# A change to a kernel

A Trainium2 kernel in raw Bass. Each change is traced through the code before it is run; then its result is given, and at the end why.

## The inputs

From the reference program:

~~~python
D_MODEL = 1024
BATCH = 1
SEQ = 128
DEPTH = 2
DEC_BATCH = 1
DEC_SEQ = 256
PAST_LEN = 128
GRID_W = 64
HEAD_DIM = 64
NA_HEADS = 4
NA_WIDTH = NA_HEADS * HEAD_DIM
NA_WIN_ROWS = 8
NA_WIN_COLS = 16
NA_QBLK_COLS = 16
NA_KBLK_COLS = NA_QBLK_COLS + NA_WIN_COLS
SC_WIDTH = 256
DA_HEADS = 4
DA_DIM = 64
DA_QK_WIDTH = 2 * DA_HEADS * DA_DIM
DA_V_WIDTH = DA_HEADS * 2 * DA_DIM
MIX_WIDTH = NA_WIDTH + SC_WIDTH + DA_V_WIDTH
IN_WIDTH = 3 * NA_WIDTH + 3 * SC_WIDTH + 2 * DA_QK_WIDTH + DA_V_WIDTH
IN_SPLITS = (NA_WIDTH, 2 * NA_WIDTH, 3 * NA_WIDTH,
             3 * NA_WIDTH + SC_WIDTH, 3 * NA_WIDTH + 2 * SC_WIDTH, 3 * NA_WIDTH + 3 * SC_WIDTH,
             3 * NA_WIDTH + 3 * SC_WIDTH + DA_QK_WIDTH, 3 * NA_WIDTH + 3 * SC_WIDTH + 2 * DA_QK_WIDTH)
QBLK = 128
ROPE_BASE = 10000.0
N_EXPERTS = 16
N_EXPERT_GROUPS = 4
EXPERTS_PER_GROUP = N_EXPERTS // N_EXPERT_GROUPS
TOP_K = 2
D_EXPERT = 256
DEEPNORM_ALPHA = (2 * DEPTH) ** 0.25
LN_EPS = 1e-5
def setup_inputs(seed: int = 0) -> dict:
    key = jax.random.key(seed)
    def nrm(i, shape, std):
        return jax.random.normal(jax.random.fold_in(key, i), shape, jnp.float32) * std
    D = D_MODEL
    return {
        "x_prompt": nrm(0, (BATCH, SEQ, D), 1.0),
        "x_sample": nrm(1, (DEC_BATCH, DEC_SEQ, D), 1.0),
        "cache_na_k": nrm(2, (DEC_BATCH, DEPTH, PAST_LEN, NA_HEADS, HEAD_DIM), 1.0),
        "cache_na_v": nrm(3, (DEC_BATCH, DEPTH, PAST_LEN, NA_HEADS, HEAD_DIM), 1.0),
        "cache_da_k": nrm(4, (DEC_BATCH, DEPTH, PAST_LEN, 2 * DA_HEADS, DA_DIM), 1.0),
        "cache_da_v": nrm(5, (DEC_BATCH, DEPTH, PAST_LEN, DA_HEADS, 2 * DA_DIM), 1.0),
        "c": nrm(6, (DEC_BATCH, D), 1.0),
        "c_ctx": nrm(7, (D,), 1.0),
        "w_mod": nrm(8, (DEPTH, D, 6 * D), 0.5 * D ** -0.5),
        "b_mod": nrm(9, (DEPTH, 6 * D), 0.02),
        "w_in": nrm(10, (DEPTH, D, IN_WIDTH), D ** -0.5),
        "na_rel_bias": nrm(11, (DEPTH, NA_HEADS, 2 * NA_WIN_ROWS - 1, 2 * NA_WIN_COLS - 1), 0.1),
        "sc_conv_w": nrm(12, (DEPTH, 3, SC_WIDTH), 3 ** -0.5),
        "sc_conv_b": nrm(13, (DEPTH, SC_WIDTH), 0.02),
        "da_lambda": nrm(14, (DEPTH, 4, DA_DIM), 0.1),
        "da_norm_g": 1.0 + nrm(15, (DEPTH, 2 * DA_DIM), 0.02),
        "w_out": nrm(16, (DEPTH, MIX_WIDTH, D), DEEPNORM_BETA * MIX_WIDTH ** -0.5),
        "ln1_g": 1.0 + nrm(17, (DEPTH, D), 0.02),
        "ln1_b": nrm(18, (DEPTH, D), 0.02),
        "w_router": nrm(19, (D, N_EXPERTS), D ** -0.5),
        "b_router": nrm(20, (N_EXPERTS,), 0.01),
        "moe_w1": nrm(21, (DEPTH, N_EXPERTS, D, D_EXPERT), D ** -0.5),
        "moe_w3": nrm(22, (DEPTH, N_EXPERTS, D, D_EXPERT), D ** -0.5),
        "moe_w2": nrm(23, (DEPTH, N_EXPERTS, D_EXPERT, D), DEEPNORM_BETA * D_EXPERT ** -0.5),
        "ln2_g": 1.0 + nrm(24, (DEPTH, D), 0.02),
        "ln2_b": nrm(25, (DEPTH, D), 0.02),
    }
def setup_inputs(seed=0):
    import zlib
    import numpy as np
    out = dict(_drawn_inputs(seed))
    spreads = {}
    factors = {'cache_na_k': 7.546,
     'cache_na_v': 6.631,
     'na_rel_bias': 64.0,
     'sc_conv_b': 30.94,
     'da_lambda': 4.216,
     'da_norm_g': 28.77,
     'b_router': 2.704}
    for name, (base, spread) in spreads.items():
        noise = np.random.default_rng([zlib.crc32(name.encode()), seed]).standard_normal(out[name].shape)
        drawn = base * np.exp(spread * noise) if base else spread * noise
        out[name] = __import__('jax').numpy.asarray(drawn.astype(out[name].dtype))
    for name, factor in factors.items():
        out[name] = (out[name] * factor).astype(out[name].dtype)
    return out
~~~

## The kernel

This version passes the check below. Parts that the changes do not touch are left out, as marked.

~~~python
from contextlib import ExitStack
import numpy as np
import concourse.bass as bass
from concourse import mybir
ALU = mybir.AluOpType
ACT = mybir.ActivationFunctionType
AX = mybir.AxisListType
F32 = mybir.dt.float32
BF16 = mybir.dt.bfloat16
U32 = mybir.dt.uint32
P = 128
D = 1024
KC = D // P
DEPTH = 2
TILES = 3
T = TILES * P
LAT = 2 * P
GRID_W = 64
DA_HEADS = 4
NA_HEADS = 4
DH = 64
E = 16
GROUPS = 4
DE = 256
HALF = 64
# ... lines 26 to 31 stand in the diff
EPS = 1e-5
MASKED = -1.0e30
RING = 8
# ... lines 35 to 41 stand in the diff
          ("dav", 0), ("dav", 1), ("nav", 0), ("scc", 0), ("scx", 0), ("scb", 0)]
PIECE_COL = {"naq": 0, "nak": 256, "nav": 512, "scb": 768, "scc": 1024, "scx": 1280,
             "daq": 1536, "dak": 2048, "dav": 2560}
V_COL = {"dav": 0, "nav": 512}
(C_ID, C_SWAP, C_COS, C_SIN, C_MASK, C_UTRI, C_IOTA, C_LT4, C_NUM, C_TOK, C_LT16, C_PREV, C_ROWS, C_HALF) = (
    0, 128, 256, 512, 768, 1476, 1604, 832, 848, 880, 888, 1144, 1400, 1416)
N_KEPT = 1476
N_CONST = 1732
SLOT_BANK = {"A": 0, "B": 2, "C": 4, "D": 6, "E": 7}
# ... lines 51 to 58 left out
    for piece, half in PIECES:
# ... lines 60 to 92 left out
def hybrid_step_kernel(nc, walls, experts_in, x_in, cond_in, cache_in, bias_in, conv_in, lam_in, lamc_in, gain_in,
# ... lines 94 to 99 left out
    with ExitStack() as ctx:
        def sb(name, shape, dt=F32):
            return ctx.enter_context(nc.sbuf_tensor(name, shape, dt))
        def sem(name):
            return ctx.enter_context(nc.semaphore(name))
        big = sb("big", [P, RING * ITEM + 2 * TILES * D + 4608])
        ring = big[:, 0:RING * ITEM].rearrange("p (s n) -> p s n", s=RING)
        expert_w = big[:, 0:BUFS * EXPERT]
# ... lines 108 to 121 left out
        wide = sb("wide", [P, 1280])
# ... lines 123 to 125 left out
        const = sb("const", [P, N_KEPT])
        constb = sb("constb", [P, 4 * P + 8], BF16)
# ... lines 128 to 134 left out
        condv = sb("condv", [P, 2, KC])
# ... lines 136 to 141 left out
        st = sb("st", [P, 24])
# ... lines 143 to 145 left out
        msr = sb("msr", [P, 4, TILES])
# ... lines 147 to 149 left out
        half = sb("half", [P, 4])
        rt = sb("rt", [P, 16, TILES * E])
# ... lines 152 to 164 stand in the diff
        swap = const[:, C_SWAP:C_SWAP + P]
        cos_t = const[:, C_COS:C_COS + LAT]
        sin_t = const[:, C_SIN:C_SIN + LAT]
        utri, ones, iota, tok = (constb[:, 0:P], constb[:, P:2 * P], constb[:, 2 * P:3 * P],
                                 constb[:, 3 * P:3 * P + 6])
# ... lines 170 to 179 left out
        hidT = shared[:, 3328:3584]
        silu = shared[:, 3584:3840]
        fetched = [shared[:, 1024 * i:1024 * i + 1024] for i in range(6)]
        arrived = [sem(f"arrived{s}") for s in range(RING)]
        ring_free = sem("ring_free")
# ... lines 185 to 191 stand in the diff
        constb_ready = sem("constb_ready")
        lam_dot, lam_exp = sem("lam_dot"), sem("lam_exp")
        stats_ready, rstd_ready, xn_ready = sem("stats_ready"), sem("rstd_ready"), sem("xn_ready")
        gained = sem("gained")
        mrow_ready, mod_stored = sem("mrow_ready"), sem("mod_stored")
        mod1_full, mod1_biased, mod1_ready = sem("mod1_full"), sem("mod1_biased"), sem("mod1_ready")
        gate1_in, mod2_in, gate2_in = sem("gate1_in"), sem("mod2_in"), sem("gate2_in")
        roped = sem("roped")
        kout_ready, state_out = sem("kout_ready"), sem("state_out")
        bias_ready = sem("bias_ready")
        max_ready, prob_ready, av_done = sem("max_ready"), sem("prob_ready"), sem("av_done")
        ms_ready, rms_ready, on_ready, mix_sc = sem("ms_ready"), sem("rms_ready"), sem("on_ready"), sem("mix_sc")
        h2_ready, h2_stored = sem("h2_ready"), sem("h2_stored")
# ... lines 205 to 211 stand in the diff
                             "down_full", "yo_ready", "yo_stored"))
        filled = sem("filled")
        silu_step = sem("silu_step")
        pick_in = [sem(f"pick_in{i}") for i in range(6)]
        x_out = sem("x_out")
        def bank(name, n=1):
            b = SLOT_BANK[plan[name][0]]
            return psum[:, b:b + n, :] if n > 1 else psum[:, b, :]
        def claim(eng, L, name):
            slot, turn = plan[name]
            eng.wait_ge(free[slot], L * turns[slot] + turn + 1)
# ... lines 223 to 227 left out
        def read_out(ins, name):
            ins.then_inc(free[plan[name][0]], 1)
        def await_read(eng, L, name):
            slot, turn = plan[name]
            eng.wait_ge(free[slot], L * turns[slot] + turn + 2)
        def before_last(L):
            return L.with_bounds(min_val=0, max_val=DEPTH - 2)
        def chain(eng, done):
            at = [0]
# ... lines 237 to 239 left out
            def link(ins):
                at[0] += 1
                ins.then_inc(done, 1)
                eng.wait_ge(done, at[0])
            return restart, link
        ps_mod1 = psum[:, 7, 480:512].rearrange("p (v k c) -> p v k c", v=2, c=2)
        psA, psB, psC, psD = (psum[:, 0:2, :].rearrange("p a b -> p (a b)"), psum[:, 2, :],
                              psum[:, 4:6, :].rearrange("p a b -> p (a b)"), psum[:, 6, :])
        passed = {e: sem(f"passed_{e}") for e in ("sp", "pe", "act", "pool")}
        def stop_here(eng, name):
            eng.sem_inc(passed[name], 1)
        block = ctx.enter_context(nc.Block())
        @block.sync
        def _(sp):
# ... lines 254 to 260 stand in the diff
                        sp.wait_ge(s, L * 16)
                    stop_here(sp, "sp")
                def fill(L, turn):
                    for s in range(RING):
                        sp.wait_ge(ring_free, L * ITEMS + turn * RING + (s + 1))
                        sp.dma_start(ring[:, s, :], walls[(L * ITEMS + RING) + turn * RING + s]).then_inc(arrived[s], 16)
                with sp.Fori(0, NEXT0 // RING) as turn:
                    fill(L, turn)
                with sp.If(L < DEPTH - 1):
                    fill(before_last(L), NEXT0 // RING)
                sp.wait_ge(table_ready, L + 1)
                stop_here(sp, "sp")
                active = sp.value_load(tabu[0:1, T_ACTIVE:T_ACTIVE + 1], min_val=1, max_val=E)
# ... lines 274 to 287 stand in the diff
                pe.wait_ge(arrived[j % RING], (L * (ITEMS // RING) + (j // RING + 2)) * 16)
                return ring[:, j % RING, :]
            def transposes(name, n, src):
                out = bank(name, 2).rearrange("p a b -> p (a b)") if n > 4 else bank(name)
# ... lines 292 to 294 left out
            def mod_vector(L, v):
                w = [item(L, MODS0 + 4 * (v - 2) + g).rearrange("p (k n) -> p k n", k=KC) for g in range(4)]
                claim(pe, L, ("mod", v))
                for k in range(KC):
                    for g in range(4):
                        ins = pe.matmul(bank(("mod", v))[32 * g:32 * g + 32, 0:256], condT[:, k, :],
                                        w[g][:, k, :], start=(k == 0), stop=(k == KC - 1),
                                        skip_group_check=True)
                        if k == KC - 1:
                            ins.then_inc(ring_free, 1)
                pe.drain().then_inc(full[plan[("mod", v)][0]], 1)
            def first_mods(items):
                for v in range(2):
                    for n in range(4):
                        w = items(4 * v + n).rearrange("p (c k n) -> p c k n", c=2, k=KC)
                        for c in range(2):
                            for k in range(KC):
                                ins = pe.matmul(ps_mod1[:, v, 2 * n + c, :], w[:, c, k, :], condT[:, k, 0:2],
                                                start=(k == 0), stop=(k == KC - 1), skip_group_check=True)
                        ins.then_inc(ring_free, 1)
                pe.drain().then_inc(mod1_full, 1)
            def first_item(j):
                pe.wait_ge(arrived[j], 16)
                return ring[:, j, :]
            def rope(L, c):
                await_read(pe, L, ("proj", c))
                claim(pe, L, ("rope", c))
                src = kT[:, c, :] if c < 4 else qT[:, c - 4, :]
# ... lines 323 to 354 left out
            def attend(L, i):
# ... lines 356 to 364 left out
                for kc in range(n):
                    v = values(kind, h, t, kc)
                    p = probT[:, i % 2, kc, :]
                    if kind == "da":
                        ins = pe.matmul(bank(name)[:, t * P:(t + 1) * P], p, v, start=(kc == 0), stop=(kc == n - 1),
                                        skip_group_check=True)
                    else:
                        r = slice(DH * (h % 2), DH * (h % 2) + DH)
                        ins = pe.matmul(bank(name)[r, t * P:(t + 1) * P], v, p, start=(kc == 0), stop=(kc == n - 1),
                                        skip_group_check=True)
                ins.then_inc(av_done, 1)
                if t == 2:
                    pe.drain().then_inc(full[plan[name][0]], 1)
            def out_proj(L, t):
# ... lines 379 to 393 left out
                if t == 2:
                    pe.drain().then_inc(full[plan[name][0]], 1)
                else:
                    produced(ins, name)
            def router(L, t):
                pe.wait_ge(h2_ready, 3 * L + t + 1)
                claim(pe, L, ("h2T", t))
                transposes(("h2T", t), KC, lambda k: h2[:, t, :].rearrange("p (a k) -> p a k", k=KC)[:, :, k])
                await_read(pe, L, ("h2T", t))
                claim(pe, L, ("logit", t))
                for k in range(KC):
# ... lines 405 to 418 stand in the diff
                        ins = pe.matmul(psD[HALF * h:HALF * h + HALF, :],
                                        xT[:, k * P + HALF * h:k * P + HALF * h + HALF],
# ... lines 421 to 448 stand in the diff
                transposes("cacheT", 6, lambda c: cache[:, c * P:(c + 1) * P])
                for t in range(TILES):
                    pe.wait_ge(xn_ready, 12 * L + t + 1)
                    claim(pe, L, ("hT", t))
                    transposes(("hT", t), KC, lambda k: xn[:, t, :].rearrange("p (a k) -> p a k", k=KC)[:, :, k])
# ... lines 454 to 456 left out
                for n, (piece, half_n) in enumerate(PIECES):
                    w = item(L, W_IN0 + n).rearrange("p (k n) -> p k n", k=KC)
                    jobs = TILES if piece in V_COL else 2
                    for j in range(jobs):
# ... lines 461 to 469 left out
                        if j == jobs - 1:
                            ins.then_inc(ring_free, 1)
                            pe.drain().then_inc(full[plan[name][0]], 1)
# ... lines 473 to 509 left out
                for t in range(TILES):
                    for s in range(t + 1):
                        pe.matmul(place[:, t * E:(t + 1) * E], ones if s < t else utri, maskb[:, s * E:(s + 1) * E],
                                  start=(s == 0), stop=(s == t), skip_group_check=True)
                for t in range(TILES):
                    ins = pe.matmul(place[:, TILES * E:TILES * E + E], ones, maskb[:, t * E:(t + 1) * E],
                                    start=(t == 0), stop=(t == TILES - 1), skip_group_check=True)
                produced(ins, "place")
# ... lines 518 to 541 stand in the diff
            copy = ACT.Copy
            def normalise(L, n, src, dst):
# ... lines 544 to 558 stand in the diff
            act.sem_inc(yo_stored, 16)
            act.sem_inc(state_out, 16)
            with act.Fori(0, DEPTH) as L:
                restart()
                for t in range(TILES):
                    normalise(L, t, x[:, t, :], xn[:, t, :])
                    if t == 0:
                        await_product(act, L, "cacheT")
                        read_out(act.activation(kT[:, :, 384:512],
# ... lines 568 to 593 left out
                def exps(i):
# ... lines 595 to 600 left out
                    for m in range(n):
                        src = bank(("score", i), 2)[:, m, 0:nk]
# ... lines 603 to 667 left out
                logit_exps(2)
                act.wait_ge(table_ready, L + 1)
# ... lines 670 to 691 stand in the diff
                act.wait_ge(gained, 6 * (DEPTH - 1) + 3 + t + 2)
                act.dma_start(y_prompt if t == 0 else y_sample[(t - 1) * P:t * P, :], x[:, t, :]).then_inc(x_out, 16)
            act.wait_ge(x_out, 48)
            act.wait_ge(state_out, 64 * DEPTH + 16)
        @block.vector
        def _(dve):
            restart, link = chain(dve, dve_done)
            tt, ts, stt = dve.tensor_tensor, dve.tensor_scalar, dve.scalar_tensor_tensor
# ... lines 700 to 704 left out
            def mod_out(L, v):
# ... lines 706 to 708 left out
                await_product(dve, L, name)
                link(tt(mrow[:, v - 2, :], bank(name)[:, 0:256], mrow[:, v - 2, :], ALU.add))
# ... lines 711 to 732 stand in the diff
                for c in range(2):
                    ins = tt(modT[:, c, :, :], ps_mod1[:, :, :, c], b, ALU.add)
                ins.then_inc(mod1_biased, 1)
                dve.wait_ge(mod1_biased, layer + 1)
                ts(modT[:, :, 1, :], modT[:, :, 1, :], 1.0, None, ALU.add).then_inc(mod1_ready, 1)
            dve.wait_ge(x_in_s, 48)
            with dve.Fori(0, DEPTH) as L:
# ... lines 740 to 743 left out
                dve.wait_ge(layer_in_s, (L + 1) * 16 * 6)
                link(tt(wide[:, 0:128].rearrange("p (a b) -> p a b", a=2), lamv[:, 0:3:2, :], lamv[:, 1:4:2, :], ALU.mult))
                for a in range(2):
                    dve.tensor_reduce(lams[:, a:a + 1], wide[:, 64 * a:64 * a + 64], AX.X, ALU.add).then_inc(lam_dot, 1)
# ... lines 748 to 758 left out
                for c in range(8):
                    name = ("rope", c)
                    await_product(dve, L, name)
                    src = (kT[:, c, :] if c < 4 else qT[:, c - 4, :])[:, P:P + LAT]
# ... lines 763 to 765 left out
                    tt(src, src, wide[:, 0:LAT], ALU.add).then_inc(roped, 1)
# ... lines 767 to 787 left out
                def probabilities(i):
# ... lines 789 to 798 left out
                    else:
                        link(dve.reciprocal(r[:, 0:1], rsum[:, i % 3, 0:1]))
                        ts(p[:, 0, :], p[:, 0, :], r[:, 0:1], None, ALU.mult).then_inc(prob_ready, 1)
                def head_norm(h):
# ... lines 803 to 805 left out
                    ts(msr[:, 1, :], msr[:, 0, :], 1.0 / P, EPS, ALU.mult, ALU.add).then_inc(ms_ready, 1)
                def head_scale(h):
                    dve.wait_ge(rms_ready, 4 * L + h + 1)
# ... lines 809 to 813 left out
                    dve.sem_inc(on_ready, 1)
                def conv(c):
# ... lines 816 to 822 left out
                    dve.sem_inc(mix_sc, 1)
# ... lines 824 to 842 left out
                def gain_bias(t):
                    link(tt(x[:, t, :], x[:, t, :], ln_b[:, 0, :], ALU.mult))
                    link(tt(x[:, t, :], x[:, t, :], ln_b[:, 1, :], ALU.add))
                    dve.sem_inc(gained, 1)
# ... lines 847 to 913 left out
                def rows(ap, n):
                    return ap.rearrange("p (u e) -> p u e", u=1).broadcast_to([P, n, E])
                def cols(ap, n):
                    return ap.rearrange("p (e u) -> p e u", u=1).broadcast_to([P, ap.shape[1], n])
                def grid(b, n, m):
                    return pair[:, b, 0:n * m].rearrange("p (a b) -> p a b", a=n)
                lt16 = const[:, C_LT16:C_LT16 + E * E].rearrange("p (a b) -> p a b", a=E)
                prev = const[:, C_PREV:C_PREV + E * E].rearrange("p (a b) -> p a b", a=E)
                num = const[:, C_NUM:C_NUM + 32]
                halves, rank, by_rank, base, bases = (rt[:, 11, 0:16], rt[:, 11, 16:32], rt[:, 11, 32:48],
# ... lines 924 to 930 left out
                link(tt(grid(0, E, E), grid(0, E, E), grid(1, E, E), ALU.add))
                link(dve.tensor_reduce(rank, grid(0, E, E), AX.X, ALU.add))
                link(tt(grid(1, E, E), rows(rank, E), cols(num[:, 0:E], E), ALU.is_equal))
                link(tt(grid(0, E, E), grid(1, E, E), rows(halves, E), ALU.mult))
# ... lines 935 to 940 stand in the diff
                link(dve.tensor_reduce(rt[:, 12, 32:48], grid(0, E, E), AX.X, ALU.add))
                link(tt(v16(0).rearrange("p (t e) -> p t e", t=TILES), rows(rt[:, 12, 32:48], TILES),
# ... lines 943 to 962 left out
                link(tt(pair[:, 0, 0:6 * (BLOCKS - 1)].rearrange("p (c b) -> p c b", c=6), cols(st[:, 8:14], BLOCKS - 1),
                        const[:, C_ROWS:C_ROWS + BLOCKS - 1].rearrange("p (u b) -> p u b", u=1)
                        .broadcast_to([P, 6, BLOCKS - 1]), ALU.is_ge))
                link(dve.tensor_reduce(st[:, 14:20], pair[:, 0, 0:6 * (BLOCKS - 1)].rearrange("p (c b) -> p c b", c=6),
                                       AX.X, ALU.add))
                link(stt(st[:, 8:14], st[:, 14:20], -float(P), st[:, 8:14], ALU.mult, ALU.add))
# ... lines 969 to 998 stand in the diff
                    i = j + first
                    dve.wait_ge(up_exp, i + 1)
                    ts(silu, silu, 1.0, None, ALU.add).then_inc(silu_step, 1)
# ... lines 1002 to 1004 left out
                    tt(silu, silu, psD[:, 0:DE], ALU.mult).then_inc(silu_step, 1)
                    dve.wait_ge(silu_step, i * 3 + 3)
                    dve.wait_ge(hidT_full, i)
                    tt(hid, silu, psD[:, DE:2 * DE], ALU.mult).then_inc(hid_ready, 1)
# ... lines 1009 to 1031 left out
        def _(pool):
# ... lines 1033 to 1040 left out
            def layer_loads(l):
                pool.dma_start(cache[:, :], cache_in[l]).then_inc(layer_in_s, 16)
                pool.dma_start(convp[:, :, :], conv_in[l]).then_inc(layer_in_s, 16)
                pool.dma_start(lamv[:, :, :], lam_in[l].partition_broadcast(P)).then_inc(layer_in_s, 16)
                pool.dma_start(lamc[:, :], lamc_in[l].partition_broadcast(P)).then_inc(layer_in_s, 16)
                pool.dma_start(gain[:, :], gain_in[l].partition_broadcast(P)).then_inc(layer_in_s, 16)
                pool.dma_start(bias[:, :, :, :], bias_in[l]).then_inc(layer_in_s, 16)
# ... lines 1048 to 1054 stand in the diff
                restart()
                pool.wait_ge(gained, 6 * L + 1)
# ... lines 1057 to 1059 left out
                    rstd(L, t)
                pool.wait_ge(layer_in_s, (L + 1) * 16 * 6)
# ... lines 1062 to 1075 stand in the diff
                pool.wait_ge(av_done, N_STEPS * (L + 1))
                stop_here(pool, "pool")
                pool.dma_start(mod2_b[:, :, :, :], mod_d[:, 1:3, :].partition_broadcast(P)).then_inc(mod2_in, 16)
# ... lines 1079 to 1084 left out
                pool.wait_ge(h2_stored, 16 * 3 * (L + 1))
                await_read(pool, L, "index")
                pool.wait_ge(table_ready, L + 1)
# ... lines 1088 to 1101 stand in the diff
                    for a in range(2):
                        pool.indirect_dma_start(fetched[2 * t + a], None, moe_d[:, :],
                                                bass.IndirectOffsetOnAxis(ridx[:, a, t:t + 1], 0))\
# ... lines 1105 to 1111 stand in the diff
                    rstd(L, 9 + t)
def _constants():
# ... lines 1114 to 1142 left out
def _experts(w1, w3, w2):
    up = np.concatenate([w1.reshape(DEPTH, E, P, KC, DE), w3.reshape(DEPTH, E, P, KC, DE)], axis=4)
    down = w2.reshape(DEPTH, E, 2, P, D).transpose(0, 1, 3, 2, 4)
    return np.concatenate([up.reshape(DEPTH, E, P, -1), down.reshape(DEPTH, E, P, -1)], axis=3).reshape(DEPTH * E, P, EXPERT)
def _weights(w_mod, w_in, w_out):
    walls = np.empty((DEPTH * ITEMS, P, ITEM), np.float32)
    for l in range(DEPTH):
        at = RING + l * ITEMS
# ... lines 1151 to 1158 left out
        for n, (piece, half) in enumerate(PIECES):
# ... lines 1160 to 1181 left out
    ins = {
        "weights": _weights(a(w_mod), a(w_in), a(w_out)),
        "experts": _experts(a(moe_w1), a(moe_w3), a(moe_w2)),
        "x": np.concatenate([a(x_prompt)[0], a(x_sample)[0]]).reshape(TILES, P, D),
        "cond": np.stack([a(c_ctx), a(c)[0]]).reshape(2, P, KC).transpose(1, 0, 2),
        "cache": cache,
# ... lines 1188 to 1199 left out
    ins = {k: np.ascontiguousarray(v) for k, v in ins.items()}
# ... lines 1201 to 1210 left out
~~~

## The check

Each version is built for the chip and then run in the instruction-level simulator with its race detector on. The run must end, and the outputs must be finite and agree with the reference within bounds. A version can fail by a data race, a semaphore race, a deadlock, NaN or inf, wrong values, a read of memory that it has not written, or a refusal by the build. The simulator fills memory that was never written with NaN and refuses most reads of bytes that still belong to an earlier tile.

## Change 1, to the kernel above

~~~diff
--- before.py
+++ after.py
@@ -26,6 +26,7 @@
 PAIRS = E // 2
 BLOCKS = (2 * T // HALF + E - 1 + T // HALF) // 2
 EXPERT = 6144
+UP = 4096
 BUFS = 4
 SCALE = DH ** -0.5
 ALPHA = (2 * DEPTH) ** 0.25
@@ -35,7 +36,9 @@
 ITEM = 2048
 N_MOD = 6
 W_IN0, MODS0, W_OUT0, NEXT0, ITEMS = 0, 12, 28, 32, 40
-T_FIRST, T_LAST, T_ACTIVE, T_COUNT, T_START, T_BLOCKS, T_WHO = 0, 1, 2, 3, 4, 12, 20
+T_FIRST, T_ACTIVE, T_COUNT, T_START, T_LAST, T_NONE, T_BLOCKS, T_WHO = 0, 1, 2, 3, 11, 12, 13, 21
+STAGES = PAIRS + 1
+COLS = BLOCKS + 1
 KCH = {"dak": 0, "nak": 4}
 QCH = {"daq": 0, "naq": 4, "scc": 6, "scx": 8, "scb": 10}
 PIECES = [("dak", 0), ("dak", 1), ("daq", 0), ("daq", 1), ("nak", 0), ("naq", 0),
@@ -152,13 +155,13 @@
         pair = wide[:, 0:1024].rearrange("p (b n) -> p b n", b=2)
         sel = v_sb[:, :, :].rearrange("p a b -> p (a b)").bitcast(BF16)[:, 0:2 * TILES * P]\
             .rearrange("p (c s) -> p c s", c=2 * TILES)
-        where = sb("where", [P, 2 * TILES, 2, BLOCKS], BF16)
+        where = sb("where", [P, 2 * TILES, 2, COLS], BF16)
         maskb = sb("maskb", [P, TILES * E], BF16)
-        gidx = sb("gidx", [P, BLOCKS], U32)
+        gidx = sb("gidx", [P, COLS], U32)
         gcol = sb("gcol", [P, 1], U32)
         ridx = sb("ridx", [P, 2, TILES], U32)
-        tab = sb("tab", [P, 36])
-        tabu = sb("tabu", [P, 36], U32)
+        tab = sb("tab", [P, 37])
+        tabu = sb("tabu", [P, 37], U32)
         gates = sb("gates", [P, 2, TILES])
         psum = ctx.enter_context(nc.psum_tensor("psum", [P, 8, 512], F32))
         ident = const[:, C_ID:C_ID + P]
@@ -185,7 +188,7 @@
         full = {s: sem(f"full_{s}") for s in SLOT_BANK}
         free = {s: sem(f"free_{s}") for s in SLOT_BANK}
         dve_done, act_done, pool_done = sem("dve_done"), sem("act_done"), sem("pool_done")
-        const_in_s, x_in_s, layer_in_s = sem("const_in"), sem("x_in"), sem("layer_in")
+        cond_in_s, const_in_s, x_in_s, layer_in_s = sem("cond_in"), sem("const_in"), sem("x_in"), sem("layer_in")
         bmod_in_s = sem("bmod_in")
         ln_in_s = sem("ln_in")
         cond_exp, cond_ready = sem("cond_exp"), sem("cond_ready")
@@ -205,7 +208,8 @@
         mask_ready, sel_ready, sidx_ready = sem("mask_ready"), sem("sel_ready"), sem("sidx_ready")
         table_ready = sem("table_ready")
         pair_done = sem("pair_done")
-        expert_in = [sem(f"expert_in{q}") for q in range(BUFS)]
+        up_in = [sem(f"up_in{q}") for q in range(BUFS)]
+        down_in = [sem(f"down_in{q}") for q in range(BUFS)]
         xg_in, gcol_ready = sem("xg_in"), sem("gcol_ready")
         xT_full, xT_ready, up_full, up_exp, hid_ready, hidT_full, hidT_ready, down_full, yo_ready, yo_stored = (
             sem(n) for n in ("xT_full", "xT_ready", "up_full", "up_exp", "hid_ready", "hidT_full", "hidT_ready",
@@ -254,7 +258,7 @@
             for s in range(RING):
                 sp.dma_start(ring[:, s, :], walls[s]).then_inc(arrived[s], 16)
             with sp.Fori(0, DEPTH) as L:
-                sp.wait_ge(pair_done, L * PAIRS + 1)
+                sp.wait_ge(pair_done, L * STAGES + 1)
                 stop_here(sp, "sp")
                 with sp.If(L > 0):
                     for s in pick_in:
@@ -274,14 +278,17 @@
                 for r in range(E):
                     q = r % BUFS
                     if r >= BUFS:
-                        sp.wait_ge(pair_done, L * PAIRS + ((r - BUFS) // 2 + 2))
+                        sp.wait_ge(pair_done, L * STAGES + ((r - BUFS) // 2 + 3))
                         stop_here(sp, "sp")
                     with sp.If(active > r - r % 2):
                         who = sp.value_load(tabu[0:1, T_WHO + r:T_WHO + r + 1], min_val=0, max_val=E - 1)
-                        sp.dma_start(expert_w[:, q * EXPERT:(q + 1) * EXPERT], experts_in[L * E + who])\
-                            .then_inc(expert_in[q], 16)
+                        sp.dma_start(expert_w[:, q * EXPERT:q * EXPERT + UP], experts_in[L * E + who, :, 0:UP])\
+                            .then_inc(up_in[q], 16)
+                        sp.dma_start(expert_w[:, q * EXPERT + UP:(q + 1) * EXPERT], experts_in[L * E + who, :, UP:EXPERT])\
+                            .then_inc(down_in[q], 16)
                     with sp.Else():
-                        sp.sem_inc(expert_in[q], 16)
+                        sp.sem_inc(up_in[q], 16)
+                        sp.sem_inc(down_in[q], 16)
         @block.tensor
         def _(pe):
             def item(L, j):
@@ -405,14 +412,15 @@
                     ins = pe.matmul(bank(("logit", t))[:, 0:E], hT[:, k, t * P:(t + 1) * P], routw[:, k, :],
                                     start=(k == 0), stop=(k == KC - 1))
                 produced(ins, ("logit", t))
-            def expert_block(i, w):
-                pe.wait_ge(xg_in, i * 16)
-                pe.wait_ge(xT_ready, i)
+            def tokens_T(L, i):
+                pe.wait_ge(xg_in, (i + L) * 16)
+                pe.wait_ge(xT_ready, i + L)
                 for k in range(KC):
                     ins = pe.transpose(psA[:, k * P:(k + 1) * P],
                                        xg.rearrange("p (a k) -> p a k", k=KC)[:, :, k], ident)
                 ins.then_inc(xT_full, 1)
-                pe.wait_ge(xT_ready, i + 1)
+            def up(L, i, w):
+                pe.wait_ge(xT_ready, i + L + 1)
                 pe.wait_ge(hid_ready, i)
                 for k in range(KC):
                     for h in range(2):
@@ -421,28 +429,54 @@
                                         w[h][:, 2 * DE * k:2 * DE * k + 2 * DE],
                                         start=(k == 0), stop=(k == KC - 1), skip_group_check=True)
                 ins.then_inc(up_full, 1)
+            def hidden_T(i):
                 pe.wait_ge(hid_ready, i + 1)
                 for k in range(2):
                     ins = pe.transpose(psB[:, k * P:(k + 1) * P], hid[:, k * P:(k + 1) * P], ident)
                 ins.then_inc(hidT_full, 1)
+            def down(i, w, n):
                 pe.wait_ge(hidT_ready, i + 1)
                 pe.wait_ge(yo_ready, i)
-                for n in range(2):
-                    for k in range(2):
-                        for h in range(2):
-                            ins = pe.matmul(psC[HALF * h:HALF * h + HALF, 512 * n:512 * n + 512],
-                                            hidT[:, k * P + HALF * h:k * P + HALF * h + HALF],
-                                            w[h][:, 2 * DE * KC + D * k + 512 * n:2 * DE * KC + D * k + 512 * n + 512],
-                                            start=(k == 0), stop=(k == 1), skip_group_check=True)
-                ins.then_inc(down_full, 1)
-            for s in SLOT_BANK:
-                pe.sem_inc(free[s], 1)
-            for s in (pair_done, xT_full, up_full, hidT_full, down_full):
-                pe.sem_inc(s, 1)
-            pe.wait_ge(const_in_s, 96)
+                for k in range(2):
+                    for h in range(2):
+                        ins = pe.matmul(psC[HALF * h:HALF * h + HALF, 512 * n:512 * n + 512],
+                                        hidT[:, k * P + HALF * h:k * P + HALF * h + HALF],
+                                        w[h][:, UP + D * k + 512 * n:UP + D * k + 512 * n + 512],
+                                        start=(k == 0), stop=(k == 1), skip_group_check=True)
+                if n == 1:
+                    ins.then_inc(down_full, 1)
+            def buffers(odd):
+                return [expert_w[:, q * EXPERT:(q + 1) * EXPERT] for q in (2 * odd, 2 * odd + 1)]
+            def stage(L, two, odd):
+                w, last_w = buffers(odd), buffers(1 - odd)
+                load = lambda at, low, high: pe.value_load(tabu[0:1, bass.ds(two * 2 + (at + odd), 1)], min_val=low, max_val=high)
+                start = load(T_START, 1, BLOCKS * DEPTH + 1)
+                blocks = load(T_BLOCKS, 0, T // HALF)
+                before = load(T_BLOCKS - 1, 0, T // HALF)
+                for h in range(2):
+                    pe.wait_ge(up_in[2 * odd + h], (L * (E // BUFS) + two + 1) * 16)
+                with pe.If(blocks > 0):
+                    up(L, start, w)
+                with pe.If(before > 0):
+                    for n in range(2):
+                        down(start - 1, last_w, n)
+                pe.drain().then_inc(pair_done, 1)
+                for h in range(2):
+                    pe.wait_ge(down_in[2 * odd + h], (L * (E // BUFS) + two + 1) * 16)
+                with pe.If(blocks > 0):
+                    tokens_T(L, start + 1)
+                    hidden_T(start)
+                    with pe.If(blocks > 1):
+                        with pe.Fori(1, blocks) as j:
+                            up(L, start + j, w)
+                            down(start + j - 1, w, 0)
+                            tokens_T(L, start + j + 1)
+                            down(start + j - 1, w, 1)
+                            hidden_T(start + j)
             pe.wait_ge(cond_ready, 2)
+            first_mods(first_item)
+            pe.wait_ge(const_in_s, 80)
             pe.wait_ge(constb_ready, 4)
-            first_mods(first_item)
             with pe.Fori(0, DEPTH) as L:
                 pe.wait_ge(layer_in_s, (L + 1) * 16 * 6)
                 claim(pe, L, "cacheT")
@@ -518,24 +552,23 @@
                 pe.wait_ge(sel_ready, L + 1)
                 claim(pe, L, "index")
                 for n in range(2 * TILES):
-                    ins = pe.matmul(bank("index")[:, 0:2 * BLOCKS], sel[:, n, :],
+                    ins = pe.matmul(bank("index")[:, 0:2 * COLS], sel[:, n, :],
                                     where[:, n, :, :].rearrange("p a b -> p (a b)"),
                                     start=(n == 0), stop=(n == 2 * TILES - 1))
                 produced(ins, "index")
                 pe.wait_ge(table_ready, L + 1)
                 stop_here(pe, "pe")
-                active = pe.value_load(tabu[0:1, T_ACTIVE:T_ACTIVE + 1], min_val=1, max_val=E)
+                first = pe.value_load(tabu[0:1, T_FIRST:T_FIRST + 1], min_val=1, max_val=BLOCKS * DEPTH + 1)
+                tokens_T(L, first)
                 with pe.Fori(0, PAIRS // 2) as two:
                     for odd in range(2):
-                        w = [expert_w[:, (2 * odd + h) * EXPERT:(2 * odd + h + 1) * EXPERT] for h in range(2)]
-                        for h in range(2):
-                            pe.wait_ge(expert_in[2 * odd + h], (L * (E // BUFS) + two + 1) * 16)
-                        with pe.If(active > two * 4 + 2 * odd):
-                            start = pe.value_load(tabu[0:1, bass.ds(two * 2 + (T_START + odd), 1)], min_val=1, max_val=BLOCKS * DEPTH + 1)
-                            blocks = pe.value_load(tabu[0:1, bass.ds(two * 2 + (T_BLOCKS + odd), 1)], min_val=1, max_val=T // HALF)
-                            with pe.Fori(0, blocks) as j:
-                                expert_block(start + j, w)
-                        pe.drain().then_inc(pair_done, 1)
+                        stage(L, two, odd)
+                end = pe.value_load(tabu[0:1, T_LAST:T_LAST + 1], min_val=2, max_val=BLOCKS * DEPTH + 1)
+                before = pe.value_load(tabu[0:1, T_BLOCKS + PAIRS - 1:T_BLOCKS + PAIRS], min_val=0, max_val=T // HALF)
+                with pe.If(before > 0):
+                    for n in range(2):
+                        down(end - 1, buffers(1), n)
+                pe.drain().then_inc(pair_done, 1)
         @block.scalar
         def _(act):
             restart, link = chain(act, act_done)
@@ -544,15 +577,15 @@
                 act.wait_ge(rstd_ready, 12 * L + n + 1)
                 act.activation(dst, src, ACT.Identity, scale=lnv[:, n % 3, 1:2],
                                bias=lnv[:, n % 3, 2:3]).then_inc(xn_ready, 1)
+            act.dma_start(condv[:, :, :], cond_in).then_inc(cond_in_s, 16)
             for t in range(TILES):
                 act.dma_start(x[:, t, :], x_in[t]).then_inc(x_in_s, 16)
-            act.dma_start(condv[:, :, :], cond_in).then_inc(const_in_s, 16)
             act.dma_start(bmod1[:, :, :, :], bmod1_in).then_inc(const_in_s, 16)
             act.dma_start(const[:, :], const_in[:, 0:N_KEPT]).then_inc(const_in_s, 16)
             act.dma_start(wide[:, 0:2 * P], const_in[:, N_KEPT:N_CONST]).then_inc(const_in_s, 16)
             act.dma_start(routw[:, :, :], router_in).then_inc(const_in_s, 16)
             act.dma_start(broute[:, :], brouter_in.partition_broadcast(P)).then_inc(const_in_s, 16)
-            act.wait_ge(const_in_s, 96)
+            act.wait_ge(cond_in_s, 16)
             act.activation(conds[:, 0, :, :], condv[:, :, :], ACT.Exp, scale=-1.0).then_inc(cond_exp, 1)
             for s in (xT_ready, up_exp, hidT_ready, yo_ready):
                 act.sem_inc(s, 1)
@@ -670,22 +703,35 @@
                 stop_here(act, "act")
                 first = act.value_load(tabu[0:1, T_FIRST:T_FIRST + 1], min_val=1, max_val=BLOCKS * DEPTH + 1)
                 count = act.value_load(tabu[0:1, T_COUNT:T_COUNT + 1], min_val=1, max_val=BLOCKS)
-                with act.Fori(0, count) as j:
-                    i = j + first
-                    act.wait_ge(xT_full, i + 1)
+                def tokens_out(i):
+                    act.wait_ge(xT_full, i + L + 1)
                     act.wait_ge(up_full, i)
                     act.activation(xT, psA, copy).then_inc(xT_ready, 1)
+                def up_exps(i):
                     act.wait_ge(up_full, i + 1)
                     act.wait_ge(hid_ready, i)
                     act.activation(silu, psD[:, 0:DE], ACT.Exp, scale=-1.0).then_inc(up_exp, 1)
+                def hidden_out(i):
                     act.wait_ge(hidT_full, i + 1)
                     act.wait_ge(down_full, i)
                     act.activation(hidT, psB[:, 0:DE], copy).then_inc(hidT_ready, 1)
+                def block_out(i, j):
                     act.wait_ge(down_full, i + 1)
                     act.wait_ge(yo_stored, i * 16)
                     act.activation(yo, psC, copy).then_inc(yo_ready, 1)
                     act.wait_ge(yo_ready, i + 1)
                     act.dma_start(moe_d[bass.ds(j * P, P), :], yo).then_inc(yo_stored, 16)
+                tokens_out(first)
+                up_exps(first)
+                tokens_out(first + 1)
+                hidden_out(first)
+                with act.If(count > 1):
+                    with act.Fori(1, count) as j:
+                        up_exps(first + j)
+                        tokens_out(first + j + 1)
+                        block_out(first + j - 1, j - 1)
+                        hidden_out(first + j)
+                block_out(first + count - 1, count - 1)
                 for t in range(TILES):
                     normalise(L, 9 + t, x[:, t, :], x[:, t, :])
             for t in range(TILES):
@@ -711,22 +757,24 @@
                 dve.sem_inc(free[plan[name][0]], 1)
                 dve.sem_inc(mrow_ready, 1)
             link(dve.memset(tab[:, :], 1.0))
+            link(dve.memset(tab[:, T_NONE:T_NONE + 1], 0.0))
             dve.sem_inc(hid_ready, 1)
             dve.sem_inc(gained, 1)
             dve.sem_inc(silu_step, 3)
             link(dve.memset(condT[:, :, :], 0.0))
             link(dve.memset(half[:, 0:3], -0.5))
             dve.memset(half[:, 3:4], EPS).then_inc(cond_ready, 1)
-            dve.wait_ge(const_in_s, 96)
-            dve.tensor_copy(constb[:, 0:P], wide[:, 0:P]).then_inc(constb_ready, 1)
-            dve.memset(constb[:, P:2 * P], 1.0).then_inc(constb_ready, 1)
-            dve.tensor_copy(constb[:, 2 * P:3 * P], wide[:, P:2 * P]).then_inc(constb_ready, 1)
-            dve.tensor_copy(constb[:, 3 * P:3 * P + 6], const[:, C_TOK:C_TOK + 6]).then_inc(constb_ready, 1)
+            dve.wait_ge(cond_in_s, 16)
             dve.wait_ge(cond_exp, 1)
             link(ts(conds[:, 1, :, :], conds[:, 0, :, :], 1.0, None, ALU.add))
             link(dve.reciprocal(conds[:, 0, :, :], conds[:, 1, :, :]))
             tt(condT[:, :, 0:2], condv[:, :, :].rearrange("p c k -> p k c"),
                conds[:, 0, :, :].rearrange("p c k -> p k c"), ALU.mult).then_inc(cond_ready, 1)
+            dve.wait_ge(const_in_s, 80)
+            dve.tensor_copy(constb[:, 0:P], wide[:, 0:P]).then_inc(constb_ready, 1)
+            dve.memset(constb[:, P:2 * P], 1.0).then_inc(constb_ready, 1)
+            dve.tensor_copy(constb[:, 2 * P:3 * P], wide[:, P:2 * P]).then_inc(constb_ready, 1)
+            dve.tensor_copy(constb[:, 3 * P:3 * P + 6], const[:, C_TOK:C_TOK + 6]).then_inc(constb_ready, 1)
             dve.wait_ge(constb_ready, 4)
             def first_mods_out(layer, b):
                 dve.wait_ge(mod1_full, layer + 1)
@@ -935,6 +983,17 @@
                 link(dve.tensor_reduce(by_rank, grid(0, E, E), AX.X, ALU.add))
                 link(tt(grid(0, E, E), prev, rows(by_rank, E), ALU.mult))
                 link(dve.tensor_reduce(base, grid(0, E, E), AX.X, ALU.add))
+                link(ts(grid(0, 1, E), halves.rearrange("p (u e) -> p u e", u=1), 0.0, None, ALU.is_gt))
+                link(dve.tensor_reduce(tab[:, T_ACTIVE:T_ACTIVE + 1], pair[:, 0, 0:E], AX.X, ALU.add))
+                link(tt(grid(0, E, E), grid(1, E, E), rows(num[:, 0:E], E), ALU.mult))
+                link(dve.tensor_reduce(tab[:, T_WHO:T_WHO + E], grid(0, E, E), AX.X, ALU.add))
+                link(dve.tensor_copy(tab[:, T_BLOCKS:T_BLOCKS + PAIRS], by_rank[:, 0::2]))
+                link(dve.tensor_reduce(tab[:, T_COUNT:T_COUNT + 1], by_rank[:, 0::2], AX.X, ALU.add))
+                link(dve.tensor_copy(tab[:, T_FIRST:T_FIRST + 1], tab[:, T_LAST:T_LAST + 1]))
+                link(ts(tab[:, T_START:T_START + PAIRS], base[:, 0::2], tab[:, T_FIRST:T_FIRST + 1], None, ALU.add))
+                link(tt(tab[:, T_LAST:T_LAST + 1], tab[:, T_FIRST:T_FIRST + 1], tab[:, T_COUNT:T_COUNT + 1], ALU.add))
+                link(dve.tensor_copy(tabu[:, :], tab[:, :]))
+                dve.sem_inc(table_ready, 1)
                 link(stt(bases, base, float(P), const[:, C_HALF + 8:C_HALF + 24], ALU.mult, ALU.add))
                 link(tt(grid(0, E, E), cols(rank, E), rows(num[:, 0:E], E), ALU.is_equal))
                 link(tt(grid(0, E, E), grid(0, E, E), rows(bases, E), ALU.mult))
@@ -969,30 +1028,19 @@
                 dve.wait_ge(state_out, 64 * (L + 1) + 16)
                 link(tt(sel, cols(st[:, 8:14], P), iota.rearrange("p (u s) -> p u s", u=1).broadcast_to([P, 6, P]),
                         ALU.is_equal))
-                blk = pair[:, 0, 0:6 * BLOCKS].rearrange("p (c b) -> p c b", c=6)
-                link(tt(blk, cols(st[:, 14:20], BLOCKS),
-                        num[:, 0:BLOCKS].rearrange("p (u b) -> p u b", u=1).broadcast_to([P, 6, BLOCKS]), ALU.is_equal))
+                blk = pair[:, 0, 0:6 * COLS].rearrange("p (c b) -> p c b", c=6)
+                link(tt(blk, cols(st[:, 14:20], COLS),
+                        num[:, 0:COLS].rearrange("p (u b) -> p u b", u=1).broadcast_to([P, 6, COLS]), ALU.is_equal))
                 for part in range(2):
                     for t in range(TILES):
                         ins = ts(where[:, t::TILES, part, :], blk[:, t::TILES, :],
                                  const[:, C_TOK + 2 * t + part:C_TOK + 2 * t + part + 1], None, ALU.mult)
                 link(ins)
                 dve.sem_inc(sel_ready, 1)
-                link(ts(pair[:, 0, 0:E], halves, 0.0, None, ALU.is_gt))
-                link(dve.tensor_reduce(tab[:, T_ACTIVE:T_ACTIVE + 1], pair[:, 0, 0:E], AX.X, ALU.add))
-                link(tt(grid(0, E, E), grid(1, E, E), rows(num[:, 0:E], E), ALU.mult))
-                link(dve.tensor_reduce(tab[:, T_WHO:T_WHO + E], grid(0, E, E), AX.X, ALU.add))
-                link(dve.tensor_copy(tab[:, T_BLOCKS:T_BLOCKS + PAIRS], by_rank[:, 0::2]))
-                link(dve.tensor_reduce(tab[:, T_COUNT:T_COUNT + 1], by_rank[:, 0::2], AX.X, ALU.add))
-                link(dve.tensor_copy(tab[:, T_FIRST:T_FIRST + 1], tab[:, T_LAST:T_LAST + 1]))
-                link(ts(tab[:, T_START:T_START + PAIRS], base[:, 0::2], tab[:, T_FIRST:T_FIRST + 1], None, ALU.add))
-                link(tt(tab[:, T_LAST:T_LAST + 1], tab[:, T_FIRST:T_FIRST + 1], tab[:, T_COUNT:T_COUNT + 1], ALU.add))
-                link(dve.tensor_copy(tabu[:, :], tab[:, :]))
-                dve.sem_inc(table_ready, 1)
                 await_product(dve, L, "index")
-                src = bank("index")[:, 0:2 * BLOCKS]
-                link(dve.tensor_copy(pair[:, 0, 0:BLOCKS], src[:, BLOCKS:2 * BLOCKS]))
-                read_out(tt(gidx[:, :], src[:, 0:BLOCKS], pair[:, 0, 0:BLOCKS], ALU.add), "index")
+                src = bank("index")[:, 0:2 * COLS]
+                link(dve.tensor_copy(pair[:, 0, 0:COLS], src[:, COLS:2 * COLS]))
+                read_out(tt(gidx[:, :], src[:, 0:COLS], pair[:, 0, 0:COLS], ALU.add), "index")
                 first = dve.value_load(tabu[0:1, T_FIRST:T_FIRST + 1], min_val=1, max_val=BLOCKS * DEPTH + 1)
                 count = dve.value_load(tabu[0:1, T_COUNT:T_COUNT + 1], min_val=1, max_val=BLOCKS)
                 with dve.Fori(0, count) as j:
@@ -1048,7 +1096,7 @@
                 for g in range(4):
                     pool.dma_start(mrow[32 * g:32 * g + 32, :, :], bmod_in[l, g].partition_broadcast(32)).then_inc(bmod_in_s, 16)
             pool.wait_ge(cond_ready, 1)
-            pool.wait_ge(const_in_s, 96)
+            pool.wait_ge(const_in_s, 80)
             layer_loads(0)
             pool.sem_inc(gcol_ready, 1)
             with pool.Fori(0, DEPTH) as L:
@@ -1062,14 +1110,14 @@
                 flat = bias[:, :, :, :].rearrange("p h s c -> p (h s) c")
                 pool.tensor_tensor(flat, flat, const[:, C_MASK:C_MASK + GRID_W].rearrange("p (u c) -> p u c", u=1)
                                    .broadcast_to([P, 6 * NA_HEADS, GRID_W]), ALU.add).then_inc(bias_ready, 1)
+                for h in range(DA_HEADS):
+                    pool.wait_ge(ms_ready, 4 * L + h + 1)
+                    pool.tensor_tensor(msr[:, 2, :], msr[:, 1, :], half[:, 0:3], ALU.pow).then_inc(rms_ready, 1)
                 with pool.If(L < 1):
                     pool.wait_ge(ln_in_s, 16)
                     pool.dma_start(moe_d.rearrange("(b p) d -> p b d", p=P),
                                    ln_b[:, 0:1, :].broadcast_to([P, BLOCKS, D])).then_inc(filled, 16)
                     pool.wait_ge(filled, 16)
-                for h in range(DA_HEADS):
-                    pool.wait_ge(ms_ready, 4 * L + h + 1)
-                    pool.tensor_tensor(msr[:, 2, :], msr[:, 1, :], half[:, 0:3], ALU.pow).then_inc(rms_ready, 1)
                 pool.wait_ge(mod_stored, (L + 1) * 8 * 16)
                 stop_here(pool, "pool")
                 pool.dma_start(gate_b[:, :, :], mod_d[:, 0, :].partition_broadcast(P)).then_inc(gate1_in, 16)
@@ -1088,14 +1136,15 @@
                 stop_here(pool, "pool")
                 first = pool.value_load(tabu[0:1, T_FIRST:T_FIRST + 1], min_val=1, max_val=BLOCKS * DEPTH + 1)
                 count = pool.value_load(tabu[0:1, T_COUNT:T_COUNT + 1], min_val=1, max_val=BLOCKS)
-                with pool.Fori(0, count) as j:
-                    i = j + first
+                with pool.Fori(0, count + 1) as j:
+                    i = j + first + L
                     pool.wait_ge(xT_full, i)
                     pool.tensor_copy(gcol[:, :], gidx[:, bass.ds(j, 1)]).then_inc(gcol_ready, 1)
                     pool.wait_ge(gcol_ready, i + 1)
                     stop_here(pool, "pool")
                     pool.indirect_dma_start(xg, None, h2_d[:, :],
                                             bass.IndirectOffsetOnAxis(gcol[:, 0:1], 0)).then_inc(xg_in, 16)
+                pool.wait_ge(xT_ready, first + count + L + 1)
                 pool.wait_ge(yo_stored, (first + count) * 16)
                 stop_here(pool, "pool")
                 for t in range(TILES):
@@ -1105,7 +1154,7 @@
                             .then_inc(pick_in[2 * t + a], 16)
                 with pool.If(L < DEPTH - 1):
                     pool.wait_ge(state_out, 64 * (L + 1) + 16)
-                    pool.wait_ge(pair_done, (L + 1) * PAIRS + 1)
+                    pool.wait_ge(pair_done, (L + 1) * STAGES + 1)
                     stop_here(pool, "pool")
                     layer_loads(before_last(L) + 1)
                 for t in range(TILES):
~~~

### Trace

1. Hunks in order.
- Constants: adds `UP = 4096`, renumbers the `T_*` table columns, adds `STAGES = 9` and `COLS = BLOCKS + 1`.
- Buffers: `where` and `gidx` grow to `COLS`; `tab` and `tabu` grow to 37 columns.
- Semaphores: adds `cond_in_s`; `expert_in` becomes `up_in` and `down_in`.
- SP: `pair_done` thresholds use `STAGES`; each expert load is split in two DMAs.
- PE helpers: `expert_block` becomes `tokens_T`, `up`, `hidden_T`, `down` and `stage`; the preamble before `pe.wait_ge(cond_ready, 2)` is altered and `first_mods` moves earlier.
- PE layer end: `tokens_T(L, first)`, eight stages and a tail stage; "index" uses `2 * COLS`.
- ACT: `condv` loads first under `cond_in_s`; the expert loop is pipelined.
- DVE: `T_NONE` is zeroed, the conditioning moves before the constants, and the table is made earlier.
- POOL: 80 replaces 96, the `rms_ready` loop moves before the fill, `count + 1` gathers run, and there is a new wait on `xT_ready`.

2. Table layout. `T_FIRST` is 0, `T_ACTIVE` 1, `T_COUNT` 2, `T_START` 3 to 10, `T_LAST` 11, `T_NONE` 12, `T_BLOCKS` 13 to 20, `T_WHO` 21 to 36. That fills 37 columns without overlap. For pair 0, `load(T_BLOCKS - 1, ...)` reads column 12, which `dve.memset(tab[:, T_NONE:T_NONE + 1], 0.0)` zeroes and `tensor_copy(tabu, tab)` carries across. `T_LAST` begins at 1.0 through the full memset, so `first` is 1 in layer 0.

3. Extra gather column. `BLOCKS` is (12 + 15 + 6) // 2 = 16, so `COLS` is 17. `blk` uses 6 * 17 = 102 of the 512 columns in that half of `pair`; the "index" output uses 34 columns of one bank. `num` has 32 entries, so 0:17 is in range. Does column `count` hold an index? No row matches that block number, the one-hot is zero, and the matmul gives 0, a legal row of `h2_d`. The gather is harmless.

4. Start-up DMA counts. `const_in_s` now receives `bmod1`, `const`, `wide`, `routw` and `broute`: 5 * 16 = 80, the new threshold on PE, DVE and POOL. ACT reads only `condv`, after `cond_in_s` reaches 16. DVE waits for `cond_in_s` and `cond_exp` before the products that use `condv`. PE runs `first_mods` after `cond_ready` reaches 2, with each item guarded by `arrived[j] >= 16`. These orders hold.

5. Split loads. The up part is 2 * 512 * 8 / 2 = 4096 columns per expert (`2 * DE * KC`), equal to `UP`; down is 2 * 1024 = 2048, and the sum is 6144. Buffer q is visited E // BUFS = 4 times per layer, so `(L * 4 + two + 1) * 16` matches for both semaphores, the `Else` branch included.

6. The removed PE preamble. The old lines were `for s in SLOT_BANK: pe.sem_inc(free[s], 1)` and `for s in (pair_done, xT_full, up_full, hidT_full, down_full): pe.sem_inc(s, 1)`, then the wait for 96. The wait returns as `pe.wait_ge(const_in_s, 80)`. Do the two seed loops return? The added PE lines run from `hidden_T`, `down`, `buffers` and `stage` directly to `cond_ready`, `first_mods`, `const_in_s` and `constb_ready`. No `sem_inc` stands among them, nor in the PE lines of the following hunk. The ACT seeds (`xT_ready, up_exp, hidT_ready, yo_ready`, `yo_stored`, `state_out`) and the DVE seeds (`hid_ready`, `gained`, `silu_step`) concern other names. The hunk header counts 54 new lines and the printed ones number 54, so nothing is hidden there.

7. Which waits went with those seeds? `claim` waits `free[slot] >= L * turns[slot] + turn + 1`. At L = 0, turn 0, that is 1. The printed increments of `free` are `read_out` and `mod_out`, both after a product has been awaited in that slot, and a product needs its claim first. With the old seed, turn 0 passed at 1 and the read made it 2, as `await_read` expects (`turn + 2`). Now each slot stands at 0 and its first claim needs 1.

8. Following PE in layer 0: `first_mods(first_item)` uses bank 7 without a claim and finishes. POOL has issued `layer_loads(0)`, so `layer_in_s` reaches 96. Then `claim(pe, L, "cacheT")` is the first claim. If "cacheT" is its slot's turn 0, PE stops there; the plan lines are left out, but whichever name is turn 0 of each slot meets the same value, and no slot can give PE its first increment. The first claim PE issues is necessarily turn 0 or later of a slot whose count is 0, so it blocks.

9. Following SP: it issues eight ring loads, then `sp.wait_ge(pair_done, L * STAGES + 1)` at L = 0 asks for 1. `pair_done` is raised only by the `pe.drain().then_inc(pair_done, 1)` lines at stage end. Those lie after the layer's projection matmuls, which need ring items 8 onward from `fill`, and `fill` comes after SP's wait. SP waits for PE and PE's items wait for SP: a cycle independent of the `free` one. ACT then waits for "cacheT" and stops too.

10. Do the new counts themselves confirm that a seed is meant? `(r - BUFS) // 2 + 3` at r = 4 asks for 3. With one seed plus two stages that is 3: stage 1 issues the last `down` on pair 0's buffers. The end-of-layer total is L * 9 + 1. These are seed-based counts, and the seed is absent. Likewise `act.wait_ge(up_full, i)` with i = 1 in `tokens_out(first)` needs a seeded 1 before any `up`; POOL's first `xT_full >= 1` needs the same.

11. Remaining places, briefly. `tokens_T` at block index start + 1 reads `xT_ready >= i + L`, consistent with one extra transpose per layer. Halting occurs before any of this runs. No access ahead of the first claim was found to race: `wide`, `const`, `condT` and bank 7 are guarded as in step 4.

12. Weighing. Two cycles are certain on every schedule: PE on the first `claim` with `free` at 0, and SP on `pair_done >= 1` with nothing to raise it. No earlier fault is visible. The forecast is a run that ends in a deadlock in layer 0, before any output.

Verdict before the run: it deadlocks (chance of passing: 3 in 100).

### Result

The version deadlocked.

~~~text
DeadlockException: Deadlock detected!
simulate(): machine quiescent with 27 timeline(s) still parked — deadlock:
  core 0 I-2741: parked on SemWait { wait: SyncWait { sync_type: semaphore, id: 109, ant_name: Some("full_A"), wait_mode: sem_ge_reg, wait_value: None, wait_reg: Some("Activation_tmp_2738") }, receive_overhead_ns: 8 }
  core 0 I-3463: parked on SemWait { wait: SyncWait { sync_type: semaphore, id: 110, ant_name: Some("full_B"), wait_mode: sem_ge_reg, wait_value: None, wait_reg: Some("DVE_tmp_3460") }, receive_overhead_ns: 7 }
  core 0 I-4457: parked on SemWait { wait: SyncWait { sync_type: semaphore, id: 152, ant_name: Some("ms_ready"), wait_mode: sem_ge_reg, wait_value: None, wait_reg: Some("Pool_tmp_4454") }, receive_overhead_ns: 35 }
[cut]
~~~

## Why change 1 failed

Another version passed the same check. Against the failing version (the hunks that bear on the fault; 7 others are left out):

~~~diff
--- before.py
+++ after.py
@@ -453,26 +457,28 @@
                 start = load(T_START, 1, BLOCKS * DEPTH + 1)
                 blocks = load(T_BLOCKS, 0, T // HALF)
                 before = load(T_BLOCKS - 1, 0, T // HALF)
-                for h in range(2):
-                    pe.wait_ge(up_in[2 * odd + h], (L * (E // BUFS) + two + 1) * 16)
+                with pe.If(before > 0):
+                    for n in range(2):
+                        down(start, last_w, n)
+                pe.drain().then_inc(pair_done, 1)
+                for weights_in in (up_in, down_in):
+                    for h in range(2):
+                        pe.wait_ge(weights_in[2 * odd + h], (L * (E // BUFS) + two + 1) * 16)
                 with pe.If(blocks > 0):
                     up(L, start, w)
-                with pe.If(before > 0):
-                    for n in range(2):
-                        down(start - 1, last_w, n)
-                pe.drain().then_inc(pair_done, 1)
-                for h in range(2):
-                    pe.wait_ge(down_in[2 * odd + h], (L * (E // BUFS) + two + 1) * 16)
-                with pe.If(blocks > 0):
                     tokens_T(L, start + 1)
                     hidden_T(start)
                     with pe.If(blocks > 1):
                         with pe.Fori(1, blocks) as j:
                             up(L, start + j, w)
-                            down(start + j - 1, w, 0)
+                            down(start + j, w, 0)
                             tokens_T(L, start + j + 1)
-                            down(start + j - 1, w, 1)
+                            down(start + j, w, 1)
                             hidden_T(start + j)
+            for s in SLOT_BANK:
+                pe.sem_inc(free[s], 1)
+            for s in (pair_done, xT_full, up_full, hidT_full, down_full):
+                pe.sem_inc(s, 1)
             pe.wait_ge(cond_ready, 2)
             first_mods(first_item)
             pe.wait_ge(const_in_s, 80)
~~~

The change rewrote the PE preamble and dropped two seed loops: `pe.sem_inc(free[s], 1)` over `SLOT_BANK`, and `pe.sem_inc(s, 1)` over `pair_done`, `xT_full`, `up_full`, `hidT_full` and `down_full`. `claim` waits for `L * turns[slot] + turn + 1`, which is 1 for turn 0 of layer 0. The printed increments of `free` come from readers of a product that must itself be claimed first, so every slot stays at 0. PE's first printed claim is `claim(pe, L, "cacheT")`, and it stops there.

The message fits. Activation is parked on `full_A`, likely at `await_product(act, L, "cacheT")`. DVE waits on `full_B`, and Pool on `ms_ready`, which DVE raises only later. PE's own entry is cut, so the pairing is likely, not printed. SP closes a second cycle: `sp.wait_ge(pair_done, L * STAGES + 1)` asks for 1.

The rule, from the code, is that a count that starts at zero needs a seed when every other increment of it lies behind a wait for 1 on it.

The repair puts both loops back before `pe.wait_ge(cond_ready, 2)`, which is a cure. In the same hunk it reorders the stage, which this hang does not need. A chip would hang too: the Trainium skill's page on debugging hangs lists unsatisfiable semaphore waits as a cause. Not run on a chip.

The trace in hindsight. Step 6 decided it by following the removed block, and steps 7 and 8 carried it to the first `claim`. The result fits a stop before any product reaches Activation; the awaited value is not printed. Which slot "cacheT" holds rested on the left-out plan lines; `full_A` makes slot A likely.

Step 9 is false in "lines at stage end": one `pe.drain().then_inc(pair_done, 1)` stands midway in `stage`, before the `down_in` waits, and the other after the loop. Its SP cycle still holds, and the passing version does not have it, since `pair_done` is seeded there. The cut message does not show SP. Step 10 is false in "The end-of-layer total is L * 9 + 1": that is the count at the start of layer L, and at its end the seeded total is (L + 1) * 9 + 1, as `pool.wait_ge(pair_done, (L + 1) * STAGES + 1)` asks. Step 3's unmatched column rested partly on left-out index lines.

To carry over. When a preamble of a raw semaphore kernel is rewritten or moved, list each removed `sem_inc` and check that every first wait for 1 on those names still has an increment that does not depend on that wait.
